# A change to a kernel

A Trainium2 kernel in raw Bass. Each change is traced through the code before it is run; then its result is given, and at the end why.

## The inputs

From the reference program:

~~~python
D_MODEL = 1024
BATCH = 1
SEQ = 1024
DEPTH = 1
D_MIX = D_MODEL
D_POOL = D_MIX // 2
POOL_WINDOWS = (2, 4, 8, 16)
N_POOL_GROUPS = len(POOL_WINDOWS)
POOL_GROUP = D_POOL // N_POOL_GROUPS
HEAD_DIM = 64
D_ATTN = D_MIX - D_POOL
N_HEADS = D_ATTN // HEAD_DIM
N_KV_HEADS = 2
GQA_GROUP = N_HEADS // N_KV_HEADS
D_KV = N_KV_HEADS * HEAD_DIM
WINDOW = 128
BLOCK = 128
IN_WIDTHS = (D_POOL, D_POOL, D_ATTN, D_KV, D_KV, D_ATTN)
D_IN = sum(IN_WIDTHS)
EPS = 1e-6
NEG_INF = -1e30
CHUNK = 64
Q_BLOCK = 128
H_FOX = 8
H_CHK = 8
W_FOX = H_FOX * HEAD_DIM
W_CHK = H_CHK * HEAD_DIM
LEFT_CHUNKS = 8
MAX_REL = 128
N_REL = 2 * MAX_REL + 1
N_BRANCH = 2
D_FF = 4 * D_MODEL
NEG = -1e30
N_IN = 3 * W_FOX + H_FOX + 3 * W_CHK + N_BRANCH * D_MODEL
SPLITS = tuple(np.cumsum([W_FOX, W_FOX, W_FOX, H_FOX, W_CHK, W_CHK, W_CHK]).tolist())
_drawn_inputs = setup_inputs
def setup_inputs(seed=0):
    out = dict(first_inputs(seed))
    for name, value in second_inputs(seed + 1).items():
        if name != "x":
            out[name + "_2"] = value
    return out
def setup_inputs(seed=0):
    import zlib
    import numpy as np
    out = dict(_drawn_inputs(seed))
    spreads = {}
    factors = {'attn_sinks': 5.432,
     'norm1_2': 8.0,
     'rel_bias_2': 3.264,
     'norm2_2': 3.597,
     'final_norm_2': 2.673}
    for name, (base, spread) in spreads.items():
        noise = np.random.default_rng([zlib.crc32(name.encode()), seed]).standard_normal(out[name].shape)
        drawn = base * np.exp(spread * noise) if base else spread * noise
        out[name] = __import__('jax').numpy.asarray(drawn.astype(out[name].dtype))
    for name, factor in factors.items():
        out[name] = (out[name] * factor).astype(out[name].dtype)
    return out
~~~

## The kernel

This version passes the check below. Parts that the changes do not touch are left out, as marked.

~~~python
from contextlib import ExitStack
import concourse.bass as bass
from concourse import mybir
ALU = mybir.AluOpType
ACT = mybir.ActivationFunctionType
F32 = mybir.dt.float32
F32R = mybir.dt.float32r
BF16 = mybir.dt.bfloat16
P = 128
S = 1024
D = 1024
NB = S // P
KT = D // P
HALF = 512
HD = 64
NH = 8
EPS = 1e-6
BIG = 1e30
# ... lines 19 to 22 left out
G_POOL = 0
G_K1, G_V1 = 6, 7
# ... lines 25 to 36 stand in the diff
CONSTS_MADE = 14
SWA, CHK, FOX = 0, 1, 2
KEY_BLOCKS = {SWA: 2, FOX: 8, CHK: 5}
PAIRS = 4
# ... lines 41 to 51 left out
            ends.append(n)
    return ends
# ... lines 54 to 61 stand in the diff
    return TWO if r in (0, 2 * PAIRS - 1) else THREE
def keys_of(kind, qb):
    n = min(qb + 1, KEY_BLOCKS[kind])
    return qb + 1 - n, n
def units_of(kind):
    out, first = [], 0
# ... lines 68 to 86 left out
        self.eng, self.sem, self.at, self.n = eng, sem, 0, 0
# ... lines 88 to 99 left out
def build(nc, x, w_in, pool_w, pool_scale, attn_sinks, w_out, norm_pre, norm_post, norm1_2, w_in_2,
# ... lines 101 to 105 left out
    x1_store = nc.dram_tensor("x1_store", (P, KT, S), F32, kind="Internal").ap()
    base = (nc.sbuf_base + 31) // 32 * 32
    KB = 1024
    used = {"top": base}
    def place(name, shape, dtype, offset):
        return nc.alloc_sbuf_tensor_at(name, shape, dtype, offset=offset)
# ... lines 112 to 118 left out
    raw = keep("raw", [P, 2, 4, P], F32)
    w_base = used["top"]
    w_hi = keep("w_hi", [P, 2, 4, P], F32R)
    w_lo = keep("w_lo", [P, 2, 4, P], F32R)
    h_hi = keep("h_hi", [P, KT, S], F32R)
    h_lo = keep("h_lo", [P, KT, S], F32R)
    rstd = keep("rstd", [P, S], F32)
    ident = keep("ident", [P, P], F32)
    ones = keep("ones", [P, P], F32R)
    rms = keep("rms", [P, 4, NB], F32)
    mean_w = keep("mean_w", [P, 1], F32)
    ident_b = keep("ident_b", [P, P], BF16)
    causal_b = keep("causal_b", [P, P], BF16)
    gains = keep("gains", [P, 5, KT], F32)
# ... lines 133 to 143 left out
    y_hi = keep("y_hi", [P, NB], F32R)
    eps_col = keep("eps_col", [P, 1], F32)
    X0 = w_base + (used["top"] - w_base + HALF - 1) // HALF * HALF
    X = place("X", [P, KT, S], F32, X0)
    O0 = X0 + 32 * KB
    O = place("O", [P, KT, S], F32, O0)
    T0 = O0 + 32 * KB
    def t_at(name, shape, dtype, kib):
        return place(name, shape, dtype, T0 + int(kib * KB))
    sq = t_at("sq", [P, 2, S], F32, 40)
    sumsq = t_at("sumsq", [P, S], F32, 48)
    diag = [t_at("diag_hi", [P, S], F32R, 40), t_at("diag_lo", [P, S], F32R, 44)]
# ... lines 156 to 177 left out
    z_swa = t_at("z_swa", [P, S], F32, 50.25)
    dist = t_at("dist", [P, 256], F32, 32)
    outside = t_at("outside", [P, 256], F32, 33)
    BUF = {SWA: dict(q=[q_st[0], q_swa1], kh=[k_hi[0]] * 2, kl=[k_lo[0]] * 2, v=[v_seq[0]] * 2,
# ... lines 182 to 189 stand in the diff
    o_lo = place("o_lo", [P, KT, S], F32R, O0)
    g_z = t_at("g_z", [P, 2, S], F32, 4)
    merge = t_at("merge", [P, KT, S], F32, 12)
    g_m = t_at("g_m", [P, 2, S], F32, 44)
    relu = t_at("relu", [P, 2, S], F32, 32)
    hid = t_at("hid", [P, 2, S], F32, 40)
    u_hi = t_at("u_hi", [P, KT, S], F32R, 0)
    u_lo = place("u_lo", [P, KT, S], F32R, O0)
    y_out = t_at("y_out", [P, 4, D], F32, 0)
    x_in = place("x_in", [P, NB, D], F32, O0)
    def f32(ap):
        return ap.bitcast(F32)
    with ExitStack() as ctx:
        ps = ctx.enter_context(nc.psum_tensor("ps", [P, 8, HALF], F32))
        def pair(n):
            return ps[:, 2 * n:2 * n + 2, :].rearrange("p b n -> p (b n)")
        def bank(n, cols=HALF):
            return ps[:, n, 0:cols]
        def sem(name):
            return ctx.enter_context(nc.semaphore(name))
# ... lines 210 to 212 left out
        raw_loaded = [sem("raw_loaded0"), sem("raw_loaded1")]
        consts_made = sem("consts_made")
        pool_made = sem("pool_made")
        hi_made = sem("hi_made")
        weights_split = sem("weights_split")
        halves_done = sem("halves_done")
        pairs_free = sem("pairs_free")
# ... lines 220 to 222 left out
        operand_hi = sem("operand_hi")
        operand_ready = sem("operand_ready")
        squared = sem("squared")
        summed = sem("summed")
        mean_done = sem("mean_done")
        root_made = sem("root_made")
        diag_made = sem("diag_made")
        spread_done = sem("spread_done")
        rstd_ready = sem("rstd_ready")
        pooled_ready = sem("pooled_ready")
# ... lines 233 to 235 left out
        act_steps = sem("act_steps")
        gated = sem("gated")
# ... lines 238 to 243 stand in the diff
        v_ready = sem("v_ready")
        scored = sem("scored")
# ... lines 246 to 250 left out
        pv_done = sem("pv_done")
        o_scaled = sem("o_scaled")
# ... lines 253 to 259 stand in the diff
        f_scaled = sem("f_scaled")
        f_exp = sem("f_exp")
# ... lines 262 to 279 left out
        w_in2_v = w_in_2.rearrange("(k p) n -> p k n", p=P)
        w_out_v = w_out.rearrange("(k p) n -> p k n", p=P)
# ... lines 282 to 287 left out
        def _(sp):
            def load(before, slot, src):
                if before is not None:
                    sp.wait_ge(weights_split, before - 1)
                    sp.sem_inc(slots_begun)
                sp.dma_start(raw[:, slot], src).then_inc(raw_loaded[slot], 16)
            def chunk(g, w, col, w_second=None, first=False):
                if not isinstance(col, int):
                    col = sp.snap(col)
                for half in range(2):
                    if w_second is None:
                        src = w[:, 4 * half:4 * half + 4, bass.ds(col, P)]
                    else:
                        src = (w, w_second)[half][:, :, bass.ds(col, P)]
                    load(None if first else 2 * g + half, half, src)
            for i in range(2):
                sp.dma_start(x_in[:, i], x[0, i * P:(i + 1) * P, :]).then_inc(x_loaded[i], 16)
            for i in range(2, NB):
                if i == 5:
                    chunk(0, w_in_v, C_POOL, first=True)
                sp.dma_start(x_in[:, i], x[0, i * P:(i + 1) * P, :]).then_inc(x_loaded[i], 16)
# ... lines 309 to 314 left out
            with sp.Fori(0, PAIRS) as j:
                chunk(G_SWA + 2 * j, w_in_v, C_Q + j * P)
# ... lines 317 to 329 stand in the diff
                        chunk(g0 + 3 * j + n, w_in2_v, cols[n] + j * P)
            with sp.Fori(0, 8) as i:
                chunk(G_GATES2 + 3 * i, w_in2_v, C_GA + i * P)
                chunk(G_GATES2 + 3 * i + 1, w_in2_v, C_GB + i * P)
# ... lines 334 to 347 left out
        def _(pool):
# ... lines 349 to 368 left out
                               base=-1, pattern=[[1, 256]], channel_multiplier=-1).then_inc(consts_made, 1)
            for h in range(NH):
# ... lines 371 to 401 stand in the diff
                half, kk = k // 4, k % 4
                if order is None:
                    order, slot = 2 * g + half, half
                else:
                    slot = order % 2
                if k == 0:
                    pe.wait_ge(pairs_free, g + 3 - dist_)
                if kk == 0:
                    pe.wait_ge(weights_split, order + 1)
                if ready is not None:
                    pe.wait_ge(ready[0], ready[1] + k)
                dst = to if split is None or half == 0 else split
                first = k == 0 or (split is not None and kk == 0)
                last = k == KT - 1 or (split is not None and kk == 3)
                w1, w2 = w_hi[:, slot, kk], w_lo[:, slot, kk]
                for n in range(2):
                    c = slice(n * HALF, (n + 1) * HALF)
                    o = bank(2 * dst + n)
                    pe.matmul(o, w1, hi[:, k, c], start=first, stop=False)
                    pe.matmul(o, w1, lo[:, k, c], start=False, stop=False)
                    mm = pe.matmul(o, w2, hi[:, k, c], start=False, stop=last)
                if kk == 3:
                    mm.then_inc(halves_done, 1)
            def chunk(g, to, dist_=2, **operand):
# ... lines 426 to 445 stand in the diff
                for b in range(NB):
                    mm = pe.transpose(ps[:, 6 + b // 4, (b % 4) * P:(b % 4 + 1) * P],
                                      tmp[:, b * P:(b + 1) * P], ident[:])
                mm.then_inc(v_turned, 1)
            def turn_heads(pair_no, qb):
                pe.wait_ge(o_scaled, 1 + 16 * pair_no + 2 * qb + 2)
                pe.wait_ge(heads_stored, 1 + pair_no * NB + qb)
                pe.transpose(bank(3, P), o_seq[:, qb % 2], ident[:]).then_inc(heads_turned, 1)
            def attention(kind, pair_no, group0, st, kv=None, g_v=None, v_no=None, g_next=None, fill=NONE,
# ... lines 455 to 458 left out
                def scores(n):
# ... lines 460 to 463 left out
                    if kind == SWA:
                        pe.wait_ge(masked, max(1, u0 + n))
                        cols = slice(k0 * P, (k0 + nk) * P)
# ... lines 467 to 573 left out
                attention(SWA, j, GROUPS[SWA] * j, j % 2, kv=j // 2, g_next=G_SWA + 2 * (j + 1),
                          fill=SWA_Q if j + 1 < PAIRS else SWA_POOL)
# ... lines 576 to 603 stand in the diff
                pe.wait_ge(staged, 5 + 2 * (r + 1))
                attention(kind, PAIRS + r, GROUP0[kind] + GROUPS[kind] * (r % PAIRS), r % 2,
                          g_v=G_HEADS2 + 3 * r + 2, v_no=r + 2, g_next=G_HEADS2 + 3 * (r + 1) + (r == 0),
                          fill=fill_of(r), ahead=r == 0)
            for k in range(KT):
                k_step(G_GATES2 + 2, k, 2, 3, hi=o_hi, lo=o_lo, ready=(branch_ready, 1), split=3)
                if k == 0:
                    turn_heads(3 * PAIRS - 1, NB - 1)
            with pe.Fori(1, 8) as i:
                g = G_GATES2 + 3 * i
                chunk(g, 0, dist_=2)
# ... lines 615 to 631 stand in the diff
                    up(i, 1)
                with pe.Fori(0, 4) as i:
                    chunk(G_MLP + 16 * c + 8 + 2 * i, 0, ready=(hidden_ready, KT * c + 1))
                    chunk(G_MLP + 16 * c + 9 + 2 * i, 1)
            def turn_result(i, ks):
                for k in ks:
                    mm = pe.transpose(ps[:, 2 * Y_PAIR[i % 4] + k // 4, (k % 4) * P:(k % 4 + 1) * P],
                                      X[:, k, i * P:(i + 1) * P], ident[:])
                if ks[-1] == KT - 1:
                    mm.then_inc(y_turned, 1)
            pe.wait_ge(x_gained, KT - 1)
            turn_result(0, range(KT - 1))
            pe.wait_ge(pairs_free, G_END + 2)
            for i in (1, 2):
                turn_result(i, range(KT - 1))
# ... lines 647 to 653 stand in the diff
                else:
                    pe.wait_ge(y_made[i % 2], (i - 4) // 2 + 1)
                turn_result(i, range(KT))
        @block.scalar
        def _(act):
            mine = Count(act, act_steps)
            def load(dst, src):
                act.dma_start(dst, src, allow_slow_non_contiguous=True).then_inc(consts_loaded, 16)
# ... lines 662 to 671 left out
            def operand_hi_k(k, src, gain, hi=h_hi):
                scale = 1.0 if gain is None else gains[:, gain, k:k + 1]
                act.activation(hi[:, k], src[:, k], ACT.Copy, scale=scale).then_inc(operand_hi, 1)
            def square(n, k, src):
                if KT * n + k >= 2:
                    act.wait_ge(summed, KT * n + k - 1)
# ... lines 678 to 685 stand in the diff
                    act.wait_ge(*readers)
                act.activation(rstd[:], pair(3), ACT.Copy).then_inc(rstd_ready, 1)
            def round_q(g, q, hh):
                act.wait_ge(pairs_free, g + 3)
                a = slice(0, HD) if hh == 0 else slice(HD, P)
                act.activation(q[a, hh], tmp[a], ACT.Copy, scale=-(HD ** -0.5)).then_inc(staged_hi, 1)
            def round_k(g, k, part):
                act.wait_ge(pairs_free, g + 3)
# ... lines 694 to 747 left out
            def pool_gate(g, g_chunk):
                act.wait_ge(pairs_free, g_chunk + 3)
                act.wait_ge(cat_ready, g)
# ... lines 751 to 756 left out
            def pair_constants(j):
                act.activation(pair_c[:, j % 2, 0:2], sinks[:, 2 * j:2 * j + 2], ACT.Copy, scale=-1.0)
                act.activation(pair_c[:, j % 2, 2:4], slopes[:, 2 * j:2 * j + 2],
                               ACT.Copy).then_inc(pair_consts, 1)
# ... lines 761 to 774 stand in the diff
            for j in range(PAIRS):
                def events(n):
                    if n == 0:
# ... lines 778 to 784 stand in the diff
                    if 1 <= n - ENDS[SWA_Q][0] <= 2:
# ... lines 786 to 804 stand in the diff
                    if kind == FOX:
                        act.dma_start(bias_fox[st][hh][:], c_rows[2 * j + hh:2 * j + hh + 1, :].broadcast_to([P, S])
# ... lines 807 to 876 left out
            act.wait_ge(halves_done, 2 * (G_OUT2 - 1))
# ... lines 878 to 880 left out
            act.wait_ge(halves_done, 2 * G_OUT2)
            for k in range(KT):
                act.dma_start(X[:, k], x1_store[:, k]).then_inc(x1_loaded[k], 16)
# ... lines 884 to 891 stand in the diff
                        g = G_MLP + 16 * c + 2 * i + b
                        act.wait_ge(pairs_free, g + 3)
                        mine.done(act.activation(hid[:, b], relu[:, b], ACT.Square))
                        mine.wait()
                        act.wait_ge(halves_done, 2 * (G_MLP + 16 * c))
                        act.activation(h_hi[:, bass.ds(2 * i + b, 1)].rearrange("p a n -> p (a n)"),
                                       hid[:, b], ACT.Copy).then_inc(hid_hi, 1)
# ... lines 899 to 907 stand in the diff
                if i >= 4:
                    act.wait_ge(out_stored[i % 4], 16)
                act.activation(y_out[:, i % 4], pair(Y_PAIR[i % 4]), ACT.Copy,
                               scale=rms[:, 2, i:i + 1]).then_inc(y_made[1], 1)
        @block.vector
        def _(dve):
            mine = Count(dve, own)
            def operand_lo(s, k, src, gain, hi=h_hi, lo=h_lo):
                dve.wait_ge(operand_hi, KT * s + k + 1)
                if gain is None:
                    ins = dve.tensor_tensor(lo[:, k], src[:, k], f32(hi[:, k]), ALU.subtract)
                else:
                    ins = dve.scalar_tensor_tensor(out=lo[:, k], in0=src[:, k], scalar=gains[:, gain, k:k + 1],
                                                   in1=f32(hi[:, k]), op0=ALU.mult, op1=ALU.subtract)
                ins.then_inc(operand_ready, 1)
            def add_square(n, k):
# ... lines 924 to 939 stand in the diff
                    mine.done(ins)
                step(dve.reciprocal(y, root))
# ... lines 942 to 959 stand in the diff
            def leave(g, to, dst, norm):
                dve.wait_ge(halves_done, 2 * g + 2)
                dve.wait_ge(rstd_ready, max(norm, 1))
                dve.tensor_tensor(dst, pair(to), rstd[:], ALU.mult).then_inc(pairs_free, 1)
                dve.wait_ge(pairs_free, g + 3)
            def rest_q(hi, q, hh):
                dve.wait_ge(staged_hi, hi + hh + 1)
                a, b = (slice(0, HD), slice(HD, P)) if hh == 0 else (slice(HD, P), slice(0, HD))
                ins = dve.scalar_tensor_tensor(out=q[b, hh], in0=tmp[a], scalar=-(HD ** -0.5),
# ... lines 969 to 971 left out
            def rest_k(hi, k, lo, part):
# ... lines 973 to 976 left out
                ins = dve.tensor_tensor(lo[dst, hh], tmp[a], f32(k[a, hh]), ALU.subtract)
# ... lines 978 to 1133 left out
                dve.wait_ge(bias_masked, j + 1)
                attention(SWA, j, GROUPS[SWA] * j, j % 2, events)
# ... lines 1136 to 1170 stand in the diff
            dve.wait_ge(staged, 6)
            leave(G_HEADS2 + 1, 2, tmp[:], 2)
            for part in K_PARTS:
# ... lines 1174 to 1176 left out
            dve.wait_ge(x1_stored, 16 * KT)
            def mask_band(r, st):
                dve.wait_ge(bias_loaded, 32 * (r + 1))
                for hh in range(2):
                    dve.memset(bias_chk[st][0:HD, hh, 576:640], BIG)
                    ins = dve.memset(bias_chk[st][HD:P, hh, 0:64], BIG)
# ... lines 1183 to 1256 left out
            def merge_branches(i):
# ... lines 1258 to 1262 left out
                dve.wait_ge(pairs_free, g + 2 + 3)
                dve.tensor_tensor(merge[:, bass.ds(i, 1)].rearrange("p a n -> p (a n)"), g_m[:, 0], g_m[:, 1],
                                  ALU.add).then_inc(merged, 1)
                dve.wait_ge(merged, i + 1)
            merge_branches(0)
            def gates(i):
                for b in range(2):
                    leave(G_GATES2 + 3 * i + b, b, g_z[:, b], 2)
            with dve.Fori(1, 7) as i:
                gates(i)
# ... lines 1273 to 1281 stand in the diff
                dve.tensor_tensor(row, pair(to), row, ALU.add).then_inc(pairs_free, 1)
# ... lines 1283 to 1291 stand in the diff
                        g = G_MLP + 16 * c + 2 * i + b
                        dve.wait_ge(halves_done, 2 * g + 2)
                        dve.wait_ge(rstd_ready, 3)
                        dve.scalar_tensor_tensor(out=relu[:, b], in0=pair(b), scalar=0.0, in1=rstd[:],
                                                 op0=ALU.max, op1=ALU.mult).then_inc(pairs_free, 1)
                        dve.wait_ge(hid_hi, KT * c + 2 * i + b + 1)
                        row = bass.ds(2 * i + b, 1)
                        dve.tensor_tensor(h_lo[:, row].rearrange("p a n -> p (a n)"), hid[:, b],
                                          f32(h_hi[:, row].rearrange("p a n -> p (a n)")),
                                          ALU.subtract).then_inc(hidden_ready, 1)
                if c < 3:
                    with dve.Fori(0, 4) as i:
                        for b in range(2):
                            g = G_MLP + 16 * c + 8 + 2 * i + b
                            dve.wait_ge(pairs_free, g + 2)
# ... lines 1307 to 1314 stand in the diff
                if i >= 4:
                    dve.wait_ge(out_stored[i % 4], 16)
                dve.tensor_scalar(y_out[:, i % 4], pair(Y_PAIR[i % 4]), rms[:, 2, i:i + 1], None,
                                  ALU.mult).then_inc(y_made[0], 1)
# ... lines 1319 to 1339 left out
~~~

## The check

Each version is built for the chip and then run in the instruction-level simulator with its race detector on. The run must end, and the outputs must be finite and agree with the reference within bounds. A version can fail by a data race, a semaphore race, a deadlock, NaN or inf, wrong values, a read of memory that it has not written, or a refusal by the build. The simulator fills memory that was never written with NaN and refuses most reads of bytes that still belong to an earlier tile.

## Change 1, to the kernel above

~~~diff
--- before.py
+++ after.py
@@ -25,12 +25,16 @@
 G_SWA = 8
 G_POOL3 = 16
 G_OUT1 = 18
-G_FORGET = 26
-G_HEADS2 = 27
-G_GATES2 = 51
-G_OUT2 = 75
-G_MLP = 83
-G_END = 147
+G_FORGET = 34
+G_HEADS2 = 35
+G_GATES2 = 59
+G_OUT2 = 83
+G_MLP = 91
+G_END = 155
+OUT1_CHUNKS = 16
+FQK_CHUNKS = 3
+RAW_ELSEWHERE = 9
+HI_ELSEWHERE = 17
 C_POOL, C_PGATE, C_Q, C_K, C_V, C_AGATE = 0, 512, 1024, 1536, 1664, 1792
 C_QA, C_KA, C_VA, C_F, C_QC, C_KC, C_VC, C_GA, C_GB = 0, 512, 1024, 1536, 1544, 2056, 2568, 3080, 4104
 CONST_LOADS = 9
@@ -54,8 +58,11 @@
 ENDS = {k: chunk_ends(k) for k in FILL}
 VALUES_PAIR, MIX_PAIR = (0, 2, 0, 0), (0, 2, 2, 2)
 Y_PAIR = (2, 0, 1, 3)
-CAT_ORDER = (0, 1, 2, 4, 5, 6, 3, 7)
+CAT_ORDER = ((0, 1, 2, 4, 5, 6, 3, 7), (0, 1, 2, 4, 5, 6, 3, 7))
 CAT_POOL, CAT_DVE = (0, 1), (2, 4, 5, 6, 3, 7)
+Y_SQUARE_BANK = 4
+X1_BANKS = ((5, 0), (7, 0))
+UPDATES = {8: (0,), 9: (1, 2), 10: (3, 4), 11: (5,), 12: (6,), 13: (7,)}
 SINK = 2 * P
 K_PARTS = [(0, 0), (0, 1), (1, 0), (1, 1)]
 def fill_of(r):
@@ -182,8 +189,14 @@
                      probs=probs_swa, probs_t=probs_t_swa, bias=bias_swa),
            FOX: dict(q=q_st, kh=k_hi, kl=k_lo, v=v_seq, probs=probs, probs_t=probs_t, bias=bias_fox),
            CHK: dict(q=q_st, kh=k_hi, kl=k_lo, v=v_seq, probs=probs, probs_t=probs_t, bias=bias_chk)}
-    addend = t_at("addend", [P, 2, S], F32, 32)
-    f_z, f_e, f_w, f_l = (place(f"f_{n}", [NH, S], F32, O0 + 4 * i * KB) for i, n in enumerate("zewl"))
+    raw_b = t_at("raw_b", [P, 2, 4, P], F32, 60)
+    w_hi_b = t_at("w_hi_b", [P, 2, 4, P], F32R, 64)
+    w_lo_b = t_at("w_lo_b", [P, 2, 4, P], F32R, 68)
+    wx_hi = t_at("wx_hi", [P, FQK_CHUNKS, 2, 4, P], F32R, 4)
+    wx_lo = t_at("wx_lo", [P, FQK_CHUNKS, 2, 4, P], F32R, 16)
+    RAW_SET, HI_SET, LO_SET = (raw, raw_b), (w_hi, w_hi_b), (w_lo, w_lo_b)
+    f_z = t_at("f_z", [NH, S], F32, 60)
+    f_e, f_w, f_l = (place(f"f_{n}", [NH, S], F32, O0 + 4 * (i + 1) * KB) for i, n in enumerate("ewl"))
     rel_in = t_at("rel_in", [NH, 257], F32, 30)
     rel_ext = t_at("rel_ext", [NH, 768], F32, 70.125)
     o_hi = place("o_hi", [P, KT, S], F32R, X0)
@@ -238,6 +251,14 @@
         cat_ready = sem("cat_ready")
         cat_lo_pool = sem("cat_lo_pool")
         cat_lo_dve = sem("cat_lo_dve")
+        raw_b_loaded = [sem("raw_b_loaded0"), sem("raw_b_loaded1")]
+        act_split = sem("act_split")
+        forget_half = sem("forget_half")
+        y_squared = sem("y_squared")
+        y_summed = sem("y_summed")
+        x1_squared = sem("x1_squared")
+        x1_summed = sem("x1_summed")
+        x1_kept = sem("x1_kept")
         staged_hi = sem("staged_hi")
         staged = sem("staged")
         v_turned = sem("v_turned")
@@ -253,7 +274,6 @@
         heads_turned = sem("heads_turned")
         heads_stored = sem("heads_stored")
         bias_loaded = sem("bias_loaded")
-        addend_made = sem("addend_made")
         x_updated = sem("x_updated")
         x1_stored = sem("x1_stored")
         x1_loaded = [sem(f"x1_loaded{k}") for k in range(KT)]
@@ -317,13 +337,18 @@
                 chunk(G_SWA + 2 * j + 1, w_in_v, C_AGATE + j * P)
             chunk(G_POOL3, w_in_v, C_POOL + 3 * P)
             chunk(G_POOL3 + 1, w_in_v, C_PGATE + 3 * P)
-            with sp.Fori(0, 8) as i:
-                chunk(G_OUT1 + i, w_out_v, i * P)
-            for half in range(2):
-                for n, col in enumerate((C_F, C_QC)):
-                    load(2 * (G_FORGET + half) + n, n, w_in2_v[:, 4 * half:4 * half + 4, col:col + P])
-            for n, col in ((1, C_KC), (2, C_VC)):
-                chunk(G_HEADS2 + n, w_in2_v, col)
+            for c in range(OUT1_CHUNKS + FQK_CHUNKS):
+                g = G_OUT1 + c
+                w, col = (w_out_v, c % 8 * P) if c < OUT1_CHUNKS else (w_in2_v, (C_F, C_QC, C_KC)[c - OUT1_CHUNKS])
+                if c == 1:
+                    sp.wait_ge(pooled_ready, 4)
+                for half in range(2):
+                    if c != 1:
+                        sp.wait_ge(weights_split, 2 * g + half - (1 if c == 0 else 3))
+                    sem_ = (raw_loaded, raw_b_loaded)[c % 2][half]
+                    sp.dma_start(RAW_SET[c % 2][:, half],
+                                 w[:, 4 * half:4 * half + 4, col:col + P]).then_inc(sem_, 16)
+            chunk(G_HEADS2 + 2, w_in2_v, C_VC)
             for g0, cols, j0 in ((G_HEADS2, (C_QC, C_KC, C_VC), 1), (G_HEADS2 + 12, (C_QA, C_KA, C_VA), 0)):
                 with sp.Fori(j0, PAIRS) as j:
                     for n in range(3):
@@ -371,31 +396,52 @@
                 pool.memset(slopes[:, h:h + 1], 2.0 ** -(h + 1)).then_inc(consts_made, 1)
             pool.memset(mean_w[:], 1.0 / D).then_inc(consts_made, 1)
             pool.tensor_scalar(ones[:], ident_b[:], 0.0, 1.0, ALU.mult, ALU.add).then_inc(consts_made, 1)
-            def chunk(g, first=False):
+            def chunk(g, first=False, raw_before=0, hi_before=0, slot_used=None):
                 for half in range(2):
-                    pool.wait_ge(raw_loaded[half], 16 * (g + 1))
-                    if not first:
+                    pool.wait_ge(raw_loaded[half], 16 * (g + 1 - raw_before))
+                    if slot_used is not None:
+                        pool.wait_ge(halves_done, slot_used + half)
+                    elif not first:
                         pool.wait_ge(halves_done, 2 * g + half - 1)
                     pool.tensor_tensor(w_hi[:, half].rearrange("p k n -> p (k n)"),
                                        raw[:, half].rearrange("p k n -> p (k n)"),
                                        f32(ones[:, 0:1]).broadcast_to([P, 4 * P]), ALU.mult).then_inc(hi_made, 1)
-                    pool.wait_ge(hi_made, 2 * g + half + 1)
+                    pool.wait_ge(hi_made, 2 * g + half + 1 - hi_before)
                     pool.tensor_tensor(w_lo[:, half], raw[:, half], f32(w_hi[:, half]),
                                        ALU.subtract).then_inc(weights_split, 1)
-            def chunks(g0, g1):
+            def chunks(g0, g1, **before):
                 with pool.Fori(g0, g1) as g:
-                    chunk(g)
+                    chunk(g, **before)
             pool.wait_ge(consts_made, CONSTS_MADE)
             chunk(0, first=True)
             chunks(1, G_OUT1 + 1)
             for k in CAT_POOL:
-                pool.wait_ge(operand_hi, KT + CAT_ORDER.index(k) + 1)
-                pool.tensor_tensor(h_lo[:, k], O[:, k], f32(h_hi[:, k]), ALU.subtract).then_inc(cat_lo_pool, 1)
-            chunks(G_OUT1 + 1, G_FORGET + 1)
-            for k in range(KT):
-                pool.wait_ge(addend_made, k + 1)
-                pool.tensor_tensor(X[:, k], X[:, k], addend[:, k % 2], ALU.add).then_inc(x_updated, 1)
-            chunks(G_FORGET + 1, G_END)
+                pool.wait_ge(operand_hi, KT + CAT_ORDER[0].index(k) + 1)
+                pool.tensor_tensor(h_lo[:, k, 0:HALF], O[:, k, 0:HALF], f32(h_hi[:, k, 0:HALF]),
+                                   ALU.subtract).then_inc(cat_lo_pool, 1)
+            for c in range(1, OUT1_CHUNKS + FQK_CHUNKS):
+                g, extra = G_OUT1 + c, c - OUT1_CHUNKS
+                for half in range(2):
+                    src = RAW_SET[c % 2][:, half]
+                    hi = HI_SET[c % 2][:, half] if extra < 0 else wx_hi[:, extra, half]
+                    lo = LO_SET[c % 2][:, half] if extra < 0 else wx_lo[:, extra, half]
+                    if half == 0 and c >= 2:
+                        pool.wait_ge(act_split, c - 1)
+                    else:
+                        if c % 2:
+                            pool.wait_ge(raw_b_loaded[half], 16 * (c // 2 + 1))
+                        else:
+                            pool.wait_ge(raw_loaded[half], 16 * (G_OUT1 + c // 2 + 1))
+                        if c == 1:
+                            pool.wait_ge(cat_ready, 4)
+                        elif extra < 0:
+                            pool.wait_ge(halves_done, 2 * g + half - 3)
+                        pool.tensor_tensor(hi.rearrange("p k n -> p (k n)"), src.rearrange("p k n -> p (k n)"),
+                                           f32(ones[:, 0:1]).broadcast_to([P, 4 * P]), ALU.mult).then_inc(hi_made, 1)
+                        pool.wait_ge(hi_made, 2 * (G_OUT1 + 1) + (half + 1 if c == 1 else c + 1))
+                    pool.tensor_tensor(lo, src, f32(hi), ALU.subtract).then_inc(weights_split, 1)
+            chunk(G_HEADS2 + 2, raw_before=RAW_ELSEWHERE, hi_before=HI_ELSEWHERE, slot_used=2 * (G_OUT1 + 14) + 1)
+            chunks(G_HEADS2 + 3, G_END, raw_before=RAW_ELSEWHERE, hi_before=HI_ELSEWHERE)
         @block.tensor
         def _(pe):
             def k_step(g, k, to, dist_, hi=h_hi, lo=h_lo, ready=None, split=None, order=None):
@@ -426,20 +472,36 @@
                 for k in range(KT):
                     k_step(g, k, to, dist_, **operand)
             def mean_square(n):
-                pe.wait_ge(summed, KT * (n + 1))
-                if n == 2:
-                    pe.wait_ge(addend_made, KT)
-                for b in range(NB):
-                    mm = pe.matmul(ps[:, 6, b:b + 1], sumsq[:, b * P:(b + 1) * P], mean_w[:],
+                tokens = range(NB)
+                if n in (1, 2):
+                    pe.wait_ge(y_summed, KT * n)
+                    tokens = range(4 * (n - 1), 4 * n)
+                elif n == 3:
+                    pe.wait_ge(x1_summed, 2 * KT)
+                else:
+                    pe.wait_ge(summed, KT * (1 + max(n - 3, 0)))
+                for i, b in enumerate(tokens):
+                    mm = pe.matmul(ps[:, 6, i:i + 1], sumsq[:, b * P:(b + 1) * P], mean_w[:],
                                    start=True, stop=True)
                 mm.then_inc(mean_done, 1)
             def spread_rms(n):
                 for part in range(2):
                     pe.wait_ge(diag_made, 2 * n + part + 1)
+                    if n in (1, 2):
+                        mm = pe.matmul(bank(8 - n), ones[:], diag[part][:, (n - 1) * HALF:n * HALF],
+                                       start=part == 0, stop=part == 1)
+                        continue
                     for b in range(2):
                         mm = pe.matmul(bank(6 + b), ones[:], diag[part][:, b * HALF:(b + 1) * HALF],
                                        start=part == 0, stop=part == 1)
                 mm.then_inc(spread_done, 1)
+            def half_step(k, n, to, w1, w2):
+                half, kk = k // 4, k % 4
+                c = slice(n * HALF, (n + 1) * HALF)
+                o = bank(to)
+                pe.matmul(o, w1[:, half, kk], h_hi[:, k, c], start=k == 0, stop=False)
+                pe.matmul(o, w1[:, half, kk], h_lo[:, k, c], start=False, stop=False)
+                return pe.matmul(o, w2[:, half, kk], h_hi[:, k, c], start=False, stop=k == KT - 1)
             def turn_v(g_v, pair_no, group0):
                 pe.wait_ge(pairs_free, g_v + 3)
                 pe.wait_ge(turned_copied, 1 + group0)
@@ -576,28 +638,52 @@
             turn_heads(PAIRS - 1, NB - 1)
             pe.wait_ge(masked, 1 + PAIRS * 16)
             mix(3)
-            for k in CAT_ORDER:
-                if k in CAT_POOL:
-                    pe.wait_ge(cat_lo_pool, CAT_POOL.index(k) + 1)
-                else:
-                    pe.wait_ge(cat_lo_dve, CAT_DVE.index(k) + 1)
-                k_step(G_OUT1, k, 0, 1)
-            chunk(G_OUT1 + 1, 1)
-            with pe.Fori(1, 4) as i:
-                chunk(G_OUT1 + 2 * i, 0)
-                chunk(G_OUT1 + 2 * i + 1, 1)
-            mean_square(1)
-            spread_rms(1)
+            for c in range(OUT1_CHUNKS):
+                g, n, i = G_OUT1 + c, c // 8, c % 8
+                pe.wait_ge(pairs_free, g + 3 - (1 if c == 0 else 2))
+                if c == 8:
+                    pe.wait_ge(cat_lo_dve, len(CAT_DVE) + KT)
+                for k in CAT_ORDER[0] if c == 0 else range(KT):
+                    if c == 0 and k in CAT_POOL:
+                        pe.wait_ge(cat_lo_pool, CAT_POOL.index(k) + 1)
+                    elif c == 0:
+                        pe.wait_ge(cat_lo_dve, CAT_DVE.index(k) + 1)
+                    if k % 4 == 0:
+                        pe.wait_ge(weights_split, 2 * g + k // 4 + 1)
+                    mm = half_step(k, n, 2 * (i % 2) + n, HI_SET[c % 2], LO_SET[c % 2])
+                    if k % 4 == 3:
+                        mm.then_inc(halves_done, 1)
+                    if c == 8 and k == 4:
+                        mean_square(1)
+                    if c == 9 and k == 3:
+                        spread_rms(1)
+            pe.wait_ge(x1_summed, KT)
+            for f in range(FQK_CHUNKS):
+                for k in range(KT):
+                    if f == 0:
+                        pe.wait_ge(operand_ready, KT + k + 1)
+                    if k % 4 == 0:
+                        pe.wait_ge(weights_split, 2 * (G_FORGET + f) + k // 4 + 1)
+                    mm = half_step(k, 0, 2 * f, wx_hi[:, f], wx_lo[:, f])
+                    if f == 0 and k == KT - 1:
+                        mm.then_inc(forget_half, 1)
+                    if f == 0 and k == 3:
+                        mean_square(2)
+                    if f == 1 and k == 3:
+                        spread_rms(2)
+            pe.wait_ge(pairs_free, G_OUT1 + OUT1_CHUNKS + 2)
             for k in range(KT):
-                for n in range(2):
-                    k_step(G_FORGET + n, k, n, 2, ready=(operand_ready, KT + 1),
-                           order=2 * (G_FORGET + k // 4) + n)
-            chunk(G_HEADS2 + 1, 2, dist_=3)
-            mean_square(2)
+                pe.wait_ge(operand_ready, 2 * KT + k + 1)
+                for f in range(FQK_CHUNKS):
+                    mm = half_step(k, 1, 2 * f + 1, wx_hi[:, f], wx_lo[:, f])
+                    if k % 4 == 3:
+                        mm.then_inc(halves_done, 1)
             for k in range(KT):
                 k_step(G_HEADS2 + 2, k, 0, 3)
-                if k == 3:
-                    spread_rms(2)
+                if k == 1:
+                    mean_square(3)
+                if k == 5:
+                    spread_rms(3)
             chunk(G_HEADS2 + 3, 1, dist_=3)
             for r in range(2 * PAIRS):
                 kind = CHK if r < PAIRS else FOX
@@ -615,17 +701,17 @@
                 chunk(g + 1, 1, dist_=3)
                 chunk(g + 2, 2, dist_=3, hi=o_hi, lo=o_lo, split=3)
             with pe.Fori(0, 4) as i:
-                chunk(G_OUT2 + 2 * i, 0, ready=(operand_ready, 2 * KT + 1))
+                chunk(G_OUT2 + 2 * i, 0, ready=(operand_ready, 3 * KT + 1))
                 chunk(G_OUT2 + 2 * i + 1, 1)
             for c in range(4):
                 def up(i, b):
-                    chunk(G_MLP + 16 * c + 2 * i + b, b, hi=u_hi, lo=u_lo, ready=(operand_ready, 3 * KT + 1))
+                    chunk(G_MLP + 16 * c + 2 * i + b, b, hi=u_hi, lo=u_lo, ready=(operand_ready, 4 * KT + 1))
                 first = 0
                 if c == 0:
                     up(0, 0)
-                    mean_square(3)
+                    mean_square(4)
                     up(0, 1)
-                    spread_rms(3)
+                    spread_rms(4)
                     first = 1
                 with pe.Fori(first, 4) as i:
                     up(i, 0)
@@ -647,7 +733,7 @@
             pe.wait_ge(x_gained, KT)
             for i in range(3):
                 turn_result(i, [KT - 1])
-            mean_square(4)
+            mean_square(5)
             for i in range(3, NB):
                 if i == 3:
                     pe.wait_ge(mean_read, 1)
@@ -678,8 +764,10 @@
                 act.activation(sq[:, k % 2], src[:, k], ACT.Square).then_inc(squared, 1)
             def inverse_rms(n, readers):
                 act.wait_ge(mean_done, n + 1)
-                act.activation(rms[:, 1], bank(6, NB), ACT.Sqrt, bias=eps_col[:, 0:1]).then_inc(root_made, 1)
-                if n in (1, 4):
+                cols = 4 if n in (1, 2) else NB
+                act.activation(rms[:, 1, 0:cols], bank(6, cols), ACT.Sqrt,
+                               bias=eps_col[:, 0:1]).then_inc(root_made, 1)
+                if n in (1, 2, 5):
                     return
                 act.wait_ge(spread_done, n + 1)
                 if readers is not None:
@@ -761,14 +849,15 @@
             def gate_of(j):
                 act.wait_ge(pairs_free, G_SWA + 2 * j + 1 + 3)
                 act.activation(O[:, 4 + j], z_swa[:], ACT.Silu).then_inc(gated, 1)
-            def concatenated(k):
+            def concatenated(h, k):
                 if k == 0:
                     act.wait_ge(halves_done, 2 * G_OUT1)
                 if k == 3:
                     act.wait_ge(cat_ready, 4)
                 if k >= 4:
-                    act.wait_ge(heads_stored, 1 + (k - 3) * NB)
-                operand_hi_k(k, O, None)
+                    act.wait_ge(heads_stored, 1 + (k - 4) * NB + 4 * (h + 1))
+                c = slice(h * HALF, (h + 1) * HALF)
+                act.activation(h_hi[:, k, c], O[:, k, c], ACT.Copy).then_inc(operand_hi, 1)
             pair_constants(0)
             for hh in range(2):
                 round_q(G_SWA, q_st[0], hh)
@@ -778,7 +867,7 @@
                         gate_of(j)
                     if j + 1 == PAIRS:
                         if n >= 16:
-                            concatenated(CAT_ORDER[n - 16])
+                            concatenated(0, CAT_ORDER[0][n - 16])
                         return
                     if n == 2:
                         pair_constants(j + 1)
@@ -786,19 +875,60 @@
                         round_q(G_SWA + 2 * (j + 1), BUF[SWA]["q"][(j + 1) % 2], n - ENDS[SWA_Q][0] - 1)
                 attention(SWA, j, GROUPS[SWA] * j, j % 2, events)
             pool_gate(3, G_POOL3 + 1)
-            for k in CAT_ORDER[3:]:
-                concatenated(k)
+            for k in CAT_ORDER[0][3:]:
+                concatenated(0, k)
+            def weights_hi(c):
+                g, extra = G_OUT1 + c, c - OUT1_CHUNKS
+                if c % 2:
+                    act.wait_ge(raw_b_loaded[0], 16 * (c // 2 + 1))
+                else:
+                    act.wait_ge(raw_loaded[0], 16 * (G_OUT1 + c // 2 + 1))
+                if extra < 0:
+                    act.wait_ge(halves_done, 2 * g - 3)
+                hi = HI_SET[c % 2][:, 0] if extra < 0 else wx_hi[:, extra, 0]
+                act.activation(hi.rearrange("p k n -> p (k n)"), RAW_SET[c % 2][:, 0].rearrange("p k n -> p (k n)"),
+                               ACT.Copy).then_inc(act_split, 1)
+            def x1_tile(h, k):
+                n, c = KT * h + k, slice(h * HALF, (h + 1) * HALF)
+                act.wait_ge(x_updated, n + 1)
+                x1 = bank(X1_BANKS[h][k % 2])
+                act.activation(h_hi[:, k, c], x1, ACT.Copy, scale=gains[:, 2, k:k + 1]).then_inc(operand_hi, 1)
+                act.activation(X[:, k, c], x1, ACT.Copy).then_inc(x1_kept, 1)
+                if n >= 2:
+                    act.wait_ge(x1_summed, n - 1)
+                act.wait_ge(x1_kept, n + 1)
+                act.activation(sq[:, k % 2, c], X[:, k, c], ACT.Square).then_inc(x1_squared, 1)
+            def store_x1(k):
+                act.wait_ge(x1_kept, KT + k + 1)
+                act.dma_start(x1_store[:, k], X[:, k]).then_inc(x1_stored, 16)
+            for c in range(OUT1_CHUNKS):
+                n, i = c // 8, c % 8
+                if c + 2 < OUT1_CHUNKS:
+                    weights_hi(c + 2)
+                if c == 0:
+                    for k in CAT_ORDER[1]:
+                        concatenated(1, k)
+                if 13 <= c < 15:
+                    weights_hi(c + 3)
+                act.wait_ge(halves_done, 2 * (G_OUT1 + c) + 2)
+                y = bank(2 * (i % 2) + n)
+                if c:
+                    act.wait_ge(y_summed, c)
+                act.activation(bank(Y_SQUARE_BANK), y, ACT.Square).then_inc(y_squared, 1)
+                act.activation(O[:, i, n * HALF:(n + 1) * HALF], y, ACT.Copy,
+                               scale=gains[:, 1, i:i + 1]).then_inc(pairs_free, 1)
+                if c == 8:
+                    inverse_rms(1, None)
+                for k in UPDATES.get(c, ()):
+                    x1_tile(0, k)
+            weights_hi(OUT1_CHUNKS + 2)
+            inverse_rms(2, None)
             for k in range(KT):
-                act.wait_ge(pairs_free, G_OUT1 + k + 3)
-                square(1, k, O)
-            inverse_rms(1, None)
-            for k in range(KT):
-                act.wait_ge(x_updated, k + 1)
-                operand_hi_k(k, X, 2)
-                act.dma_start(x1_store[:, k], X[:, k]).then_inc(x1_stored, 16)
-            for k in range(KT):
-                square(2, k, X)
-            inverse_rms(2, (pairs_free, G_OUT1 + 2))
+                x1_tile(1, k)
+                if k:
+                    store_x1(k - 1)
+            store_x1(KT - 1)
+            inverse_rms(3, (pairs_free, G_OUT1 + 2))
             act.wait_ge(band_stored, 16 * NH)
             def load_bias(kind, j, st):
                 for hh in range(2):
@@ -884,8 +1014,8 @@
             for k in range(KT):
                 act.wait_ge(pairs_free, G_OUT2 + k + 3)
                 operand_hi_k(k, X, 3, u_hi)
-                square(3, k, X)
-            inverse_rms(3, (pairs_free, G_OUT2 + 2))
+                square(1, k, X)
+            inverse_rms(4, (pairs_free, G_OUT2 + 2))
             for c in range(4):
                 def up(i):
                     for b in range(2):
@@ -899,9 +1029,9 @@
                 mine.loop(4, 2, up)
             for k in range(KT):
                 act.wait_ge(pairs_free, G_END - KT + k + 3)
-                square(4, k, X)
+                square(2, k, X)
                 act.activation(X[:, k], X[:, k], ACT.Copy, scale=gains[:, 4, k:k + 1]).then_inc(x_gained, 1)
-            inverse_rms(4, None)
+            inverse_rms(5, None)
             act.wait_ge(scale_ready, 1)
             for i in range(1, NB, 2):
                 act.wait_ge(y_turned, i + 1)
@@ -924,16 +1054,17 @@
                 dve.wait_ge(squared, KT * n + k + 1)
                 if k == 0:
                     if n:
-                        dve.wait_ge(mean_done, n)
+                        dve.wait_ge(mean_done, n + 3)
                     dve.tensor_copy(sumsq[:], sq[:, 0]).then_inc(summed, 1)
                 else:
                     dve.wait_ge(summed, KT * n + k)
                     dve.tensor_tensor(sumsq[:], sumsq[:], sq[:, k % 2], ALU.add).then_inc(summed, 1)
             def inverse_root(n):
                 dve.wait_ge(root_made, n + 1)
-                ms, root, y, t = (rms[:, c] for c in range(4))
-                ins = dve.tensor_scalar(ms, bank(6, NB), EPS, None, ALU.add)
-                if n == 4:
+                cols = 4 if n in (1, 2) else NB
+                ms, root, y, t = (rms[:, c, 0:cols] for c in range(4))
+                ins = dve.tensor_scalar(ms, bank(6, cols), EPS, None, ALU.add)
+                if n == 5:
                     ins.then_inc(mean_read, 1)
                     dve.wait_ge(mean_read, 1)
                 else:
@@ -942,18 +1073,19 @@
                 step(dve.tensor_tensor(t, ms, y, ALU.mult))
                 step(dve.tensor_tensor(t, t, y, ALU.mult))
                 step(dve.tensor_scalar(t, t, -0.5, 1.5, ALU.mult, ALU.add))
-                if n == 4:
+                if n == 5:
                     dve.tensor_tensor(y, y, t, ALU.mult).then_inc(scale_ready, 1)
                     return
                 step(dve.tensor_tensor(y, y, t, ALU.mult))
-                step(dve.tensor_scalar(y_hi[:], y, 1.0, None, ALU.mult))
-                for part, col in enumerate((f32(y_hi[:]), t)):
-                    dve.tensor_tensor(diag[part][:].rearrange("p (b n) -> p b n", n=P),
-                                      ident[:].rearrange("p (a n) -> p a n", a=1).broadcast_to([P, NB, P]),
-                                      col.rearrange("p (b a) -> p b a", a=1).broadcast_to([P, NB, P]),
+                step(dve.tensor_scalar(y_hi[:, 0:cols], y, 1.0, None, ALU.mult))
+                tokens = slice((n - 1) * HALF, n * HALF) if n in (1, 2) else slice(0, S)
+                for part, col in enumerate((f32(y_hi[:, 0:cols]), t)):
+                    dve.tensor_tensor(diag[part][:, tokens].rearrange("p (b n) -> p b n", n=P),
+                                      ident[:].rearrange("p (a n) -> p a n", a=1).broadcast_to([P, cols, P]),
+                                      col.rearrange("p (b a) -> p b a", a=1).broadcast_to([P, cols, P]),
                                       ALU.mult).then_inc(diag_made, 1)
                     if part == 0:
-                        step(dve.tensor_tensor(t, y, f32(y_hi[:]), ALU.subtract))
+                        step(dve.tensor_tensor(t, y, f32(y_hi[:, 0:cols]), ALU.subtract))
             def step(ins):
                 mine.done(ins)
                 mine.wait()
@@ -1136,35 +1268,73 @@
             for j in range(PAIRS):
                 swa_pair(j)
             store(PAIRS - 1, NB - 1)
+            def cat_lo(h, k):
+                c = slice(h * HALF, (h + 1) * HALF)
+                dve.wait_ge(operand_hi, KT * (h + 1) + CAT_ORDER[h].index(k) + 1)
+                dve.tensor_tensor(h_lo[:, k, c], O[:, k, c], f32(h_hi[:, k, c]),
+                                  ALU.subtract).then_inc(cat_lo_dve, 1)
             for k in CAT_DVE:
                 if k == 3:
                     dve.wait_ge(gated, 8)
                     pool_out(3)
-                dve.wait_ge(operand_hi, KT + CAT_ORDER.index(k) + 1)
-                dve.tensor_tensor(h_lo[:, k], O[:, k], f32(h_hi[:, k]), ALU.subtract).then_inc(cat_lo_dve, 1)
-            dve.wait_ge(cat_lo_pool, len(CAT_POOL))
+                cat_lo(0, k)
+            for k in CAT_ORDER[1]:
+                cat_lo(1, k)
+            def add_y(c):
+                n, i = c // 8, c % 8
+                sums = sumsq[:, n * HALF:(n + 1) * HALF]
+                dve.wait_ge(y_squared, c + 1)
+                if i == 0:
+                    dve.tensor_copy(sums, bank(Y_SQUARE_BANK)).then_inc(y_summed, 1)
+                else:
+                    dve.wait_ge(y_summed, c)
+                    dve.tensor_tensor(sums, bank(Y_SQUARE_BANK), sums, ALU.add).then_inc(y_summed, 1)
+            def add_x1(h, k):
+                n, c = KT * h + k, slice(h * HALF, (h + 1) * HALF)
+                dve.wait_ge(x1_squared, n + 1)
+                if k == 0:
+                    dve.wait_ge(mean_done, 2 + h)
+                    dve.tensor_copy(sumsq[:, c], sq[:, k % 2, c]).then_inc(x1_summed, 1)
+                else:
+                    dve.wait_ge(x1_summed, n)
+                    dve.tensor_tensor(sumsq[:, c], sumsq[:, c], sq[:, k % 2, c], ALU.add).then_inc(x1_summed, 1)
+            def rest_x1(h, k):
+                n, c = KT * h + k, slice(h * HALF, (h + 1) * HALF)
+                dve.wait_ge(x1_kept, n + 1)
+                dve.scalar_tensor_tensor(out=h_lo[:, k, c], in0=bank(X1_BANKS[h][k % 2]), scalar=gains[:, 2, k:k + 1],
+                                         in1=f32(h_hi[:, k, c]), op0=ALU.mult,
+                                         op1=ALU.subtract).then_inc(operand_ready, 1)
+                add_x1(h, k)
+            def update(h, k):
+                n, c = KT * h + k, slice(h * HALF, (h + 1) * HALF)
+                x1 = bank(X1_BANKS[h][k % 2])
+                if k == 0:
+                    dve.wait_ge(spread_done, 2 + h)
+                if k >= 2:
+                    dve.wait_ge(operand_ready, KT + n - 1)
+                step(dve.tensor_tensor(x1, O[:, k, c], bank(7 - h), ALU.mult))
+                dve.tensor_tensor(x1, x1, X[:, k, c], ALU.add).then_inc(x_updated, 1)
+                if k:
+                    rest_x1(h, k - 1)
+            for c in range(OUT1_CHUNKS):
+                add_y(c)
+                if c == 7:
+                    dve.wait_ge(cat_lo_pool, len(CAT_POOL))
+                    inverse_root(1)
+                for k in UPDATES.get(c, ()):
+                    update(0, k)
+                if c == 13:
+                    rest_x1(0, KT - 1)
+            inverse_root(2)
+            dve.wait_ge(forget_half, 1)
+            dve.wait_ge(weights_split, 2 * G_HEADS2 + 2)
+            step(dve.tensor_copy(f_z[:, 0:HALF], bank(0)[0:NH]))
             for k in range(KT):
-                dve.wait_ge(halves_done, 2 * (G_OUT1 + k) + 2)
-                dve.tensor_copy(O[:, k], pair(k % 2)).then_inc(pairs_free, 1)
-                add_square(1, k)
-            inverse_root(1)
-            dve.wait_ge(spread_done, 2)
-            def add_post(k):
-                if k >= 2:
-                    dve.wait_ge(x_updated, k - 1)
-                dve.scalar_tensor_tensor(out=addend[:, k % 2], in0=O[:, k], scalar=gains[:, 1, k:k + 1],
-                                         in1=pair(3), op0=ALU.mult, op1=ALU.mult).then_inc(addend_made, 1)
-            add_post(0)
-            add_post(1)
-            for k in range(KT):
-                if k + 2 < KT:
-                    add_post(k + 2)
-                operand_lo(2, k, X, 2)
-            dve.wait_ge(halves_done, 2 * G_HEADS2 + 2)
-            dve.tensor_copy(f_z[:], pair(0)[0:NH]).then_inc(pairs_free, 1)
-            for k in range(KT):
-                add_square(2, k)
-            inverse_root(2)
+                update(1, k)
+            rest_x1(1, KT - 1)
+            dve.wait_ge(halves_done, 2 * (G_FORGET + FQK_CHUNKS))
+            dve.tensor_copy(f_z[:, HALF:S], bank(1)[0:NH]).then_inc(pairs_free, 1)
+            inverse_root(3)
             leave(G_HEADS2, 1, tmp[:], 2)
             for hh in range(2):
                 rest_q(12, q_st[0], hh)
@@ -1273,9 +1443,9 @@
                 merge_branches(i)
             gates(KT - 1)
             for k in range(KT - 1):
-                operand_lo(3, k, merge, None)
+                operand_lo(5, k, merge, None)
             merge_branches(KT - 1)
-            operand_lo(3, KT - 1, merge, None)
+            operand_lo(5, KT - 1, merge, None)
             def add_to_residual(g, to, n):
                 dve.wait_ge(halves_done, 2 * g + 2)
                 row = X[:, bass.ds(n, 1)].rearrange("p a n -> p (a n)")
@@ -1283,9 +1453,9 @@
             for k in range(KT):
                 dve.wait_ge(x1_loaded[k], 16)
                 add_to_residual(G_OUT2 + k, k % 2, k)
-                operand_lo(4, k, X, 3, u_hi, u_lo)
-                add_square(3, k)
-            inverse_root(3)
+                operand_lo(6, k, X, 3, u_hi, u_lo)
+                add_square(1, k)
+            inverse_root(4)
             for c in range(4):
                 with dve.Fori(0, 4) as i:
                     for b in range(2):
@@ -1307,8 +1477,8 @@
                             add_to_residual(g, b, 2 * i + b)
             for k in range(KT):
                 add_to_residual(G_END - KT + k, k % 2, k)
-                add_square(4, k)
-            inverse_root(4)
+                add_square(2, k)
+            inverse_root(5)
             dve.wait_ge(scale_ready, 1)
             for i in range(0, NB, 2):
                 dve.wait_ge(y_turned, i + 1)
~~~

### Trace

1. Hunks in order.
 - Constants: G_FORGET 34, G_HEADS2 35, G_END 155; 16 half-width out1 chunks and three FQK chunks.
 - Tables: X1_BANKS, UPDATES, Y_SQUARE_BANK 4.
 - Placement: raw_b, w_hi_b, w_lo_b at T+60/64/68 KiB; wx_hi, wx_lo at T+4/16; f_z at T+60; addend goes.
 - Semaphores: eight names added, addend_made removed.
 - SP: 19 chunks alternate between two raw sets.
 - Pool: the matching splits, with half 0's hi moved to ACT.
 - PE: half_step, new mean_square and spread_rms indices, FQK in two halves.
 - ACT: concatenated(h,k), weights_hi, y squares, x1_tile, store_x1.
 - DVE: add_square and inverse_root indices, cat_lo, add_y, update, rest_x1, f_z; later operand_lo indices 5 and 6.

2. Load counts. Chunks 0..17 put 16*18 on each raw_loaded. c=0 gives 16*19, and c=2 is awaited at 16*(18+1+1)=320, the 20th load. c=18 is awaited at 16*28. HEADS2+2 (g=37) waits 16*(38-9)=16*29. The odd c of 1..17 number nine, so RAW_ELSEWHERE fits. For c=17, raw_b_loaded waits 16*9. Reuse: c=2 half 0 waits weights_split 37, exactly c=0's first split; chunk 37 half 0 waits 73, c=18's first split.

3. Split counts. hi_made is 38 after c=0, then 39 and 40 for c=1. c=2 half 1 waits 38+3=41, and c=18 reaches 57. Chunk 37 waits 75-17=58. ACT issues weights_hi(2..15) at c=0..13, 16 at c=13, 17 at c=14, then 18, so act_split c-1 names the right tile. Does ACT overwrite w_hi still in use? weights_hi(2) waits halves_done 37. CAT_ORDER runs 0,1,2,4,5,6,3,7, and its first increment falls at k=3, when half 0 is finished. For chunk 37, slot_used=65 is c=14's first half. Closed.

4. PE accumulation. half_step starts at k=0 and stops at k=7, also in CAT_ORDER. Banks are 0/2 for n=0 and 1/3 for n=1. pairs_free stands at 20; c=0 needs 20, c=1 needs 20, c=2 needs 21 (c=0 freed by ACT). After c=15 it is 36, which the FQK second half awaits. The f_z copy makes 37, the need of k_step(37, dist 3); leave(G_HEADS2) then reaches 38. halves_done: 36+32=68, plus six gives 74=2*(34+3).

5. Bank 4. ACT squares into it and waits y_summed c; DVE reads after y_squared c+1. Was mix(3) still being read from pair 2? Chunk 0 needs k=3's low part, behind pool_out(3) and cat_ready 4. Does f=2 overwrite the last square? PE has awaited y_summed 16 in mean_square(2), during f=0. Neither overlap survives.

6. Banks 5, 0 and 7 for x1. DVE writes twice with step between; ACT's two reads precede x1_kept, and rest_x1 reads only after `x1_kept, n + 1`. update(0,2) waits operand_ready 9, rest_x1(0,0); update(1,2) waits 17, rest_x1(1,0). Could f=0 hit bank 0 early? `pe.wait_ge(x1_summed, KT)` covers rest_x1(0,7). update(1,1) reuses bank 0 only after the stepped f_z copy, itself behind forget_half. Each VectorE operation takes only one PSUM tensor input, as the Trainium skill's "PSUM — Partial Sum Buffer" requires, and the different-engine accesses to a bank are kept apart by these waits.

7. Banks 6 and 7 for norms. spread 1 fills bank 7, spread 2 fills bank 6; update reads bank(7-h). mean_square(2) follows y_summed 16, after DVE's bank 6 read. mean_square(3) waits x1_summed 16, after the last bank 6 read by update(1,7). spread_rms(3) needs diag_made 7 and 8, supplied by inverse_root(3) after the f_z copy.

8. The cycle at c=8/9. PE chunk 8 awaits cat_lo_dve 14; DVE supplies it after ACT's concatenated(1,k) at c=0, which needs halves_done 37 first. ACT c=8 sets root_made 2, DVE makes diag 3 and 4, PE chunk 9 at k=3 spreads. ACT meanwhile waits x_updated 1. Chunk 9 needs pairs_free 28 (c=7 freed) and weights_hi(9) issued at ACT c=7; both exist. At c=13, weights_hi(16) needs a load behind weights_split 65, which is c=14 half 0, supplied by ACT c=12's weights_hi(14). At c=14, load 17 needs 67, from weights_hi(15). No cycle.

9. sq aliases diag. x1_tile(0) uses columns 0:512 after spread_done 2, x1_tile(1) uses 512:1024 after spread_done 3; diag uses the same halves. inverse_root(3) waits root_made 4, behind x1_summed 16. sumsq: add_x1(0,0) waits mean_done 2 and (1,0) waits 3, so PE has finished each half.

10. O, h_hi and X. ACT overwrites O[:,0,0:512] after chunk 0, which needed all first-half low parts; c=8 follows cat_lo_dve 14. x1_tile(1) writes h_hi second-half columns after chunk 15. heads_stored 5 for h=0, k=4 is pair 0's first four blocks. store_x1(k) waits x1_kept 8+k+1, so both halves of X are complete.

11. Later indices. operand_hi is 8+16+16=40, so merge is s=5 and u is s=6. operand_ready is 24 before merge, so 3*KT+1 and 4*KT+1 match. add_square(1) waits mean_done 4, (2) waits 5; mean_square(4) waits summed 16, (5) waits 24. rstd_ready stays 1, 2, 3.

12. f_z overlays raw_b. DVE waits weights_split 72, both splits of c=17; its half 0 split followed ACT's read through act_split. f_e, f_w, f_l lie in O rows 1 to 3, whose readers end at update(1,7).

13. Overlap with hidden users. w_lo_b spans T+68..72, rel_ext T+70.125..73.125. Pool first writes w_lo_b after cat_ready 4; the rel_ext store and any other wait on band_stored are left out. The new SP loads also skip slots_begun, whose waiter, if any, is not printed. Neither shows a failure in printed lines, though both leave doubt.

14. Numbers. y is squared before its gain, O holds the gained value, and the update multiplies by spread rms and adds X, as the old addend did. ACT's Copy into F32R gives hi, and lo subtracts that stored hi.

15. Forecast: a pass is more likely. The riskiest new access is the reuse of bank 0 by x1 tiles between forget halves, closed by x1_summed 8, forget_half and the stepped f_z copy. The remaining risk is an unordered access at T+60..72 against unprinted users.

Verdict before the run: it passes the check (chance of passing: 75 in 100).

### Result

The version passed the check. It also gave the right result on a Trainium2 chip.

## Why change 1 passed

A near version failed with a data race:

~~~text
PsumBankConflict: PSUM bank conflict (core 0): DVE READ(ps) and the earlier Activation READ(ps) both use PSUM bank 0, partitions 0-31, and nothing orders them: the earlier instruction is Activation instruction #264 and engine DVE is only synchronized with Activation instructions through #262.
Prior Instruction I-9708 : ACT Activation out=[dt.float32@sq_77_set+1024:[[2048, 128], [1, 512]]] in=[dt.float32@ps_set:[[4096, 128], [1, 512]], 0, 1, 0] func=ActivationFunctionType.Square  update:S[x1_squared]++1
[cut]
~~~

From that version to this one:

~~~diff
--- before.py
+++ after.py
@@ -897,5 +897,6 @@
                 if n >= 2:
                     act.wait_ge(x1_summed, n - 1)
-                act.activation(sq[:, k % 2, c], x1, ACT.Square).then_inc(x1_squared, 1)
+                act.wait_ge(x1_kept, n + 1)
+                act.activation(sq[:, k % 2, c], X[:, k, c], ACT.Square).then_inc(x1_squared, 1)
             def store_x1(k):
                 act.wait_ge(x1_kept, KT + k + 1)
@@ -1300,5 +1301,5 @@
             def rest_x1(h, k):
                 n, c = KT * h + k, slice(h * HALF, (h + 1) * HALF)
-                dve.wait_ge(operand_hi, 3 * KT + n + 1)
+                dve.wait_ge(x1_kept, n + 1)
                 dve.scalar_tensor_tensor(out=h_lo[:, k, c], in0=bank(X1_BANKS[h][k % 2]), scalar=gains[:, 2, k:k + 1],
                                          in1=f32(h_hi[:, k, c]), op0=ALU.mult,
@@ -1311,5 +1312,4 @@
                     dve.wait_ge(spread_done, 2 + h)
                 if k >= 2:
-                    dve.wait_ge(x1_squared, n - 1)
                     dve.wait_ge(operand_ready, KT + n - 1)
                 step(dve.tensor_tensor(x1, O[:, k, c], bank(7 - h), ALU.mult))
~~~

The place most easily broken is the x1 tile in banks 5, 0 and 7, which DVE writes and both ACT and DVE then read. The Trainium skill's "PSUM — Partial Sum Buffer" counts two engines' reads of one bank and quadrant at the same time as a collision; the message applies the same rule.

In the near version, ACT read the bank three times: the Copy into `h_hi`, the Copy into `X`, and `act.activation(sq[:, k % 2, c], x1, ACT.Square)`. `rest_x1` waited only for `dve.wait_ge(operand_hi, 3 * KT + n + 1)`, the first read. The message has DVE synchronized through #262 and names the Square, #264, with output `sq`+1024 and 512 columns, so h=0 and odd k. The DVE instruction is not named; it is likely `rest_x1`'s `scalar_tensor_tensor` on `bank(X1_BANKS[h][k % 2])`.

Now the Square reads `X[:, k, c]` in SBUF after `act.wait_ge(x1_kept, n + 1)`. The Copy carrying `x1_kept` is ACT's last read of the bank, and ACT is in order, so `dve.wait_ge(x1_kept, n + 1)` puts both reads first. Overwriting is held by `dve.wait_ge(operand_ready, KT + n - 1)`: for n=2 it waits for 9, which is `rest_x1(0, 0)`, itself behind x1_kept.

The trace in hindsight. The forecast was right. Step 6 decided it: "ACT's two reads precede x1_kept, and rest_x1 reads only after" that count, exactly the ordering the near version lacked.

Step 12 is false in "whose readers end at update(1,7)": `O[:, k, c]` is read by `update(1, k)`, so rows 1 to 3 are last read by update(1,3). The placement stays safe.

Step 13 rested on left-out lines: users of T+60 to T+72, and `slots_begun`. The pass shows neither produced a reported fault in the simulator; the chip run gave the right result.

To carry over. When a PSUM tile is read by two engines, check that the second engine's wait covers the first engine's last read of that bank, as it does when the semaphore is raised by that read or by a later compute instruction of that engine, and not only its first read, even where both only read.
